# A change to a kernel

A Trainium2 kernel in Tile. Each change is traced through the code before it is run; then its result is given, and at the end why.

## The inputs

From the reference program:

~~~python
D_MODEL = 2048
BATCH = 1
SEQ = 256
DEPTH = 1
N_MEM = 256
HG_HEADS = 16
HG_KDIM = 128
HG_VDIM = 128
D_HG = HG_HEADS * HG_KDIM
D_HG_V = HG_HEADS * HG_VDIM
M2_HEADS = 32
M2_HEADDIM = 64
D_M2 = M2_HEADS * M2_HEADDIM
M2_GROUPS = 8
M2_DSTATE = 128
M2_CONV = 4
D_XBC = D_M2 + 2 * M2_GROUPS * M2_DSTATE
CHUNK = 64
XA_HEADS = 4
XA_HEADDIM = D_MODEL // XA_HEADS
D_FF = 5632
FFN_CONV = 3
NORM_EPS = 1e-6
M2_NORM_EPS = 1e-5
LB_FLOOR = 1e-30
IN_SPLITS = (D_HG, D_HG, D_HG_V, D_HG_V, D_M2, D_XBC, M2_HEADS, D_MODEL, D_MODEL)
N_IN = D_HG + D_HG + D_HG_V + D_HG_V + D_M2 + D_XBC + M2_HEADS + D_MODEL + D_MODEL
kernel_name = "hybrid_hgrn2_mamba2_gated_xattn_convglu"
_drawn_inputs = setup_inputs
def setup_inputs(seed: int = 0) -> dict:
    key = jax.random.key(seed)
    ks = jax.random.split(key, 32)
    L = DEPTH
    f32 = jnp.float32
    def nrm(k, shape, scale):
        return jax.random.normal(k, shape, f32) * scale
    dt0 = jnp.exp(jax.random.uniform(ks[8], (L, M2_HEADS), f32) * (math.log(0.1) - math.log(0.001))
                  + math.log(0.001))
    return {
        "x": nrm(ks[0], (BATCH, SEQ, D_MODEL), 1.0),
        "mem": nrm(ks[1], (BATCH, N_MEM, D_MODEL), 1.0),
        "mix_norm_g": 1.0 + nrm(ks[2], (L, D_MODEL), 0.02),
        "w_in": nrm(ks[3], (L, D_MODEL, N_IN), D_MODEL ** -0.5),
        "hg_lb_logits": 1.0 + nrm(ks[4], (L, D_HG), 0.3),
        "hg_norm_g": 1.0 + nrm(ks[5], (L, D_HG_V), 0.02),
        "m2_conv_w": nrm(ks[6], (L, M2_CONV, D_XBC), M2_CONV ** -0.5),
        "m2_conv_b": nrm(ks[7], (L, D_XBC), 0.02),
        "m2_dt_bias": dt0 + jnp.log(-jnp.expm1(-dt0)),
        "m2_A_log": jnp.log(jax.random.uniform(ks[9], (L, M2_HEADS), f32, 1.0, 16.0)),
        "m2_D": 1.0 + nrm(ks[10], (L, M2_HEADS), 0.1),
        "m2_norm_g": 1.0 + nrm(ks[11], (L, D_M2), 0.02),
        "w_branch_hg": nrm(ks[12], (L, D_HG_V, D_MODEL), D_HG_V ** -0.5),
        "w_branch_m2": nrm(ks[13], (L, D_M2, D_MODEL), D_M2 ** -0.5),
        "w_out": nrm(ks[14], (L, D_MODEL, D_MODEL), D_MODEL ** -0.5),
        "mem_norm_g": 1.0 + nrm(ks[15], (D_MODEL,), 0.02),
        "xa_norm_g": 1.0 + nrm(ks[16], (L, D_MODEL), 0.02),
        "xa_wq": nrm(ks[17], (L, D_MODEL, D_MODEL), D_MODEL ** -0.5),
        "xa_wkv": nrm(ks[18], (L, D_MODEL, 2 * D_MODEL), D_MODEL ** -0.5),
        "xa_wo": nrm(ks[19], (L, D_MODEL, D_MODEL), D_MODEL ** -0.5),
        "ffn_norm_g": 1.0 + nrm(ks[20], (L, D_MODEL), 0.02),
        "ffn_w_up": nrm(ks[21], (L, D_MODEL, 2 * D_FF), D_MODEL ** -0.5),
        "ffn_conv_w": nrm(ks[22], (L, FFN_CONV, D_FF), FFN_CONV ** -0.5),
        "ffn_conv_b": nrm(ks[23], (L, D_FF), 0.02),
        "ffn_w_down": nrm(ks[24], (L, D_FF, D_MODEL), D_FF ** -0.5),
        "final_norm_g": 1.0 + nrm(ks[25], (D_MODEL,), 0.02),
    }
def setup_inputs(seed=0):
    import zlib
    import numpy as np
    out = dict(_drawn_inputs(seed))
    spreads = {}
    factors = {'hg_norm_g': 5.746,
     'm2_conv_b': 4.096,
     'm2_norm_g': 6.069,
     'mem_norm_g': 8.0,
     'xa_norm_g': 8.0,
     'ffn_norm_g': 4.325,
     'ffn_conv_b': 6.233,
     'final_norm_g': 2.725}
    for name, (base, spread) in spreads.items():
        noise = np.random.default_rng([zlib.crc32(name.encode()), seed]).standard_normal(out[name].shape)
        drawn = base * np.exp(spread * noise) if base else spread * noise
        out[name] = __import__('jax').numpy.asarray(drawn.astype(out[name].dtype))
    for name, factor in factors.items():
        out[name] = (out[name] * factor).astype(out[name].dtype)
    return out
~~~

## The kernel

This version passes the check below. Parts that the changes do not touch are left out, as marked.

~~~python
from contextlib import ExitStack
import numpy as np
import concourse.bass as bass
import concourse.tile as tile
from concourse import mybir
from concourse._compat import with_exitstack
F32 = mybir.dt.float32
F32R = mybir.dt.float32r
I32 = mybir.dt.int32
U8 = mybir.dt.uint8
AF = mybir.ActivationFunctionType
ALU = mybir.AluOpType
# ... lines 13 to 15 left out
P = 128
T = 256
D = 2048
KD = D // P
FF = 5632
KF = FF // P
FP = 4
FPK = KF // FP
HEADS = 16
GROUPS = 8
EPS = 1e-6
M2_EPS = 1e-5
LN2 = 0.6931471805599453
LEVELS = (1, 2, 4, 8, 16, 32, 64)
PCOLS = {}
_off = 0
for _n, _w in (("mem_g", KD), ("mix_g", KD), ("xa_g", KD), ("ffn_g", KD), ("fin_g", KD),
               ("hg_g", KD), ("m2_g", KD), ("lb", KD), ("m2_cw", 128), ("m2_cb", 32),
               ("m2_d", KD), ("f_cw", KF * 3), ("f_cb", KF), ("dtb", 1), ("alog", 1)):
    PCOLS[_n] = (_off, _w)
    _off += _w
NPAR = _off
# ... lines 38 to 43 stand in the diff
def hybrid_trunk(ctx, tc, xT, memT, par, cst, msk, w_k0, w_ka, w_va, w_hg, w_hv, w_ghg, w_bhg, w_dt,
                 w_m2, w_gm2, w_bm2, w_out, w_q, w_o, w_up, w_dn, outT):
    nc = tc.nc
    V, S, G, PE = nc.vector, nc.scalar, nc.gpsimd, nc.tensor
    cp = ctx.enter_context(tc.tile_pool(name="cp", bufs=1))
    dp = ctx.enter_context(tc.tile_pool(name="dp", bufs=1, space=DRAM))
    big = ctx.enter_context(tc.tile_pool(name="big", bufs=1))
    wp = ctx.enter_context(tc.tile_pool(name="wp", bufs=3))
# ... lines 52 to 57 stand in the diff
            order += [w_hv[h // 4, i] for i in range(4)]
        order += [w_hg[h, i] for i in range(3)]
    order += [w_dt[0]] + [w_m2[0, i] for i in range(6)]
    for n in range(KD):
        order += [w_ghg[n], w_bhg[n]]
    for g in range(1, GROUPS):
        order += [w_m2[g, i] for i in range(6)]
    NF = 3
    order += [w_gm2[n] for n in range(NF)]
    for n in range(KD):
        if n + NF < KD:
            order.append(w_gm2[n + NF])
        order.append(w_bm2[n])
    order += [w_out[n] for n in range(KD)]
# ... lines 72 to 74 left out
    order += [w_up[c, i] for c in range(KF) for i in range(2)]
    order += [w_dn[n, i] for n in range(KD) for i in range(FP)]
    AHEAD = 2
    WB = 5
    ready = []
    state = {"issued": 0, "used": 0}
    def halves(w, c, d):
        raw, cols, parts = w
        half = (cols // 256) * 128
        a, b = (0, half) if c < half else (half, cols)
        if c == a:
            hi = wp.tile([P, 1024], F32R, name="hi", bufs=WB)
            lo = wp.tile([P, 1024], F32R, name="lo", bufs=WB)
            parts.append((a, b, hi, lo))
        _, _, hi, lo = parts[-1]
        S.copy(out=hi[:, c - a:d - a], in_=raw[:, c:d])
        V.tensor_tensor(out=lo[:, c - a:d - a], in0=raw[:, c:d],
                        in1=hi[:, c - a:d - a].bitcast(F32), op=ALU.subtract)
    def fetch(pool=wp, name="raw", bufs=3):
        src = order[state["issued"]]
        state["issued"] += 1
        w = (pool.tile([P, 2048], F32, name=name, bufs=bufs), src.shape[1], [])
        return src, w
    def issue():
        src, w = fetch()
        cols = w[1]
        nc.sync.dma_start(out=w[0][:, 0:cols], in_=src)
        half = (cols // 256) * 128
        halves(w, 0, half)
        halves(w, half, cols)
# ... lines 105 to 116 stand in the diff
    def weights():
        step()
        prefetch(1 + AHEAD)
        state["used"] += 1
        return viewer(ready.pop(0))
    def viewer(parts):
        def view(j, width):
            for a, b, hi, lo in parts:
                if a <= j * width < b:
# ... lines 126 to 150 stand in the diff
        for i in range(4):
            w = weights()
            for j in range(4):
                k = 4 * i + j
                wh, wl = w(j, 512)
# ... lines 156 to 164 stand in the diff
        S.copy(out=tmp, in_=ps[:, T:2 * T])
        V.tensor_tensor(out=out, in0=ps[:, 0:T], in1=tmp, op=ALU.add)
    def join_add(pool, ps, res, out):
        tmp = pool.tile([P, T], F32, name="jt", bufs=2)
        V.tensor_tensor(out=out, in0=ps[:, 0:T], in1=res, op=ALU.add)
        S.copy(out=tmp, in_=ps[:, T:2 * T])
        V.tensor_tensor(out=out, in0=out, in1=tmp, op=ALU.add)
    def split_scaled(dst, src, g):
        S.activation(out=dst[:, 0:T], in_=src, func=AF.Copy, scale=g)
        V.scalar_tensor_tensor(out=dst[:, T:2 * T], in0=src, scalar=g, in1=dst[:, 0:T].bitcast(F32),
                               op0=ALU.mult, op1=ALU.subtract)
    def split(dst, src):
        S.copy(out=dst[:, 0:T], in_=src)
        V.tensor_tensor(out=dst[:, T:2 * T], in0=src, in1=dst[:, 0:T].bitcast(F32), op=ALU.subtract)
    def rsqrt(out, ps, scale, eps_t):
        S.activation(out=out, in_=ps, func=AF.Ln, bias=eps_t, scale=scale)
        S.activation(out=out, in_=out, func=AF.Exp, scale=-0.5)
    def sumsq(pool, acc, src, first):
        if first:
            S.activation(out=acc, in_=src, func=AF.Square)
        else:
            sq = pool.tile([P, T], F32, name="sq", bufs=2)
            S.activation(out=sq, in_=src, func=AF.Square)
# ... lines 188 to 199 stand in the diff
    s2 = big.tile([P, KD, 512], F32R, name="s2")
    par_t = cp.tile([P, NPAR], F32, name="par_t")
    cst_t = cp.tile([P, CONSTW], F32, name="cst_t")
    msk_t = cp.tile([P, MASKW], U8, name="msk_t")
    ones = cp.tile([P, P], F32, name="ones")
    eps_t = cp.tile([P, 1], F32, name="eps_t")
    eps2_t = cp.tile([P, 1], F32, name="eps2_t")
    G.memset(ones, 1.0)
    G.memset(eps_t, EPS)
    G.memset(eps2_t, M2_EPS)
    def pc(name, i=0, n=1):
        o, _ = PCOLS[name]
        return par_t[:, o + i:o + i + n]
    eye = cst_t[:, 0:P]
    smask = cst_t[:, P:P + T]
    tri = cst_t[:, P + T:P + T + P]
    eyeb = cst_t[:, P + T + P:CONSTW]
    kT_d = dp.tile([P, KD, T], F32, name="kT_d")
    h2_d = dp.tile([P, KD, T], F32, name="h2_d")
    cum_d = dp.tile([32, T], F32, name="cum_d")
    r_mc = cp.tile([P, 2], F32, name="r_mc")
    with tc.tile_pool(name="st", bufs=1) as st:
        mraw = st.tile([P, KD, T], F32, name="mraw")
        xraw = big.tile([P, KD, T], F32, name="h")
        mski = st.tile([P, MASKW], I32, name="mski")
        macc = st.tile([P, T], F32, name="macc")
        xacc = st.tile([P, T], F32, name="xacc")
        r_mb = st.tile([P, T], F32, name="r_mb")
        r_xb = st.tile([P, T], F32, name="r_xb")
        nc.scalar.dma_start(out=par_t[:, 0:8 * KD], in_=par[:, 0:8 * KD])
# ... lines 230 to 236 stand in the diff
        def first_block(k, raw):
            split_scaled(s1[:, k, :], mraw[:, k, :], pc("mem_g", k))
            hi = wp.tile([P, 1024], F32R, name="hi", bufs=WB)
            lo = wp.tile([P, 1024], F32R, name="lo", bufs=WB)
            for c, d in ((0, W // 2), (W // 2, W)) if k < 2 else ((0, W),):
                S.copy(out=hi[:, c:d], in_=raw[:, c:d])
                V.tensor_tensor(out=lo[:, c:d], in0=raw[:, c:d], in1=hi[:, c:d].bitcast(F32),
# ... lines 244 to 252 stand in the diff
            if kk == 0:
                for k in range(2):
                    nc.sync.dma_start(out=mraw[:, k, :], in_=memT[:, k, :])
                    nc.sync.dma_start(out=raw[:, k * W:(k + 1) * W],
                                      in_=w_k0[kk, :, k * W:(k + 1) * W])
            else:
                nc.sync.dma_start(out=mraw[:, 2 * kk:2 * kk + 2, :], in_=memT[:, 2 * kk:2 * kk + 2, :])
                nc.sync.dma_start(out=raw, in_=w_k0[kk])
            for i in range(2):
# ... lines 262 to 292 stand in the diff
                    split(s2[:, k, :], u)
            kt = st.tile([P, T], F32, name="kt", bufs=2)
            join(st, ps, kt)
            V.tensor_tensor(out=kt, in0=kt, in1=r_mb, op=ALU.mult)
            nc.sync.dma_start(out=kT_d[:, n, :], in_=kt)
        V.tensor_copy(out=msk_t, in_=mski)
        lb = st.tile([P, 4, KD], F32, name="lb")
        V.tensor_tensor(out=lb[:, 0], in0=pc("lb", 0, KD), in1=pc("lb", 0, KD), op=ALU.subtract)
        S.activation(out=lb[:, 0], in_=lb[:, 0], func=AF.Exp)
        V.reciprocal(out=lb[:, 1], in_=lb[:, 0])
        V.tensor_tensor(out=lb[:, 0], in0=lb[:, 0], in1=lb[:, 1], op=ALU.mult)
        V.tensor_tensor(out=lb[:, 1], in0=lb[:, 0], in1=lb[:, 0], op=ALU.subtract)
        qsc = cp.tile([P, KD], F32, name="qsc")
        V.tensor_scalar(out=qsc, in0=lb[:, 1], scalar1=-(P ** -0.5), scalar2=P ** -0.5,
                        op0=ALU.mult, op1=ALU.add)
        V.tensor_scalar(out=lb[:, 2], in0=lb[:, 1], scalar1=1e-30, scalar2=2.0 ** 60,
                        op0=ALU.max, op1=ALU.mult)
        S.activation(out=lb[:, 3], in_=lb[:, 2], func=AF.Ln)
        lnl = cp.tile([P, KD], F32, name="lnl")
        nlnl = cp.tile([P, KD], F32, name="nlnl")
        V.tensor_scalar(out=lnl, in0=lb[:, 3], scalar1=-60.0 * LN2, scalar2=None, op0=ALU.add)
        V.tensor_scalar(out=nlnl, in0=lnl, scalar1=-1.0, scalar2=None, op0=ALU.mult)
    pm = big.tile([P, KD, T], F32, name="h")
    mx = ctx.enter_context(ExitStack())
    mp = mx.enter_context(tc.tile_pool(name="mp", bufs=1))
# ... lines 318 to 320 left out
    ones_r = mp.tile([P, P], F32R, name="ones_r")
    V.tensor_copy(out=ones_r, in_=ones)
# ... lines 323 to 326 left out
        S.activation(out=w, in_=x, func=AF.Exp, scale=-1.0)
        S.activation(out=w, in_=w, func=AF.Ln, bias=1.0)
    def free(t, off, dims):
        return bass.AP(t.tensor, t.offset + off, [list(t.ap[0])] + [list(d) for d in dims])
    vtok = {}
    def hg_project(h):
        if h % 4 == 0:
            ps = project_tok(s2)
            v = mp.tile([P, 2, 512], F32, name="vc", bufs=2)
            for g in range(2):
                S.copy(out=v[:, g, :], in_=ps[g])
            vtok["v"] = v
        v = vtok["v"]
        kq = mp.tile([P, 2, T], F32, name="kq", bufs=2)
        zz = mp.tile([P, 2, T], F32, name="sz", bufs=2)
        ps = project(s2)
        tmp = mp.tile([P, T], F32, name="jt", bufs=2)
        S.activation(out=tmp, in_=ps[:, T:2 * T], func=AF.Copy, scale=qsc[:, h:h + 1])
        V.scalar_tensor_tensor(out=kq[:, 1, :], in0=ps[:, 0:T], scalar=qsc[:, h:h + 1], in1=tmp,
                               op0=ALU.mult, op1=ALU.add)
        ps = project(s2)
        join(mp, ps, zz[:, 0, :])
        ps = project(s2)
        join(mp, ps, zz[:, 1, :])
        return kq, zz, v
    def hg_scan(h, kq, zz, v):
        hv = (h % 4) * P
        w = mp.tile([P, 3, T], F32, name="w", bufs=1)
        S.activation(out=w[:, 0:2, :], in_=zz, func=AF.Abs)
        S.activation(out=w[:, 2, :], in_=zz[:, 0, :], func=AF.Abs, bias=nlnl[:, h:h + 1])
        softplus_neg_abs(w, w, absolute=True)
        lf = mp.tile([P, T], F32, name="lf", bufs=1)
        V.tensor_scalar(out=lf, in0=zz[:, 0, :], scalar1=lnl[:, h:h + 1], scalar2=0.0,
                        op0=ALU.max, op1=ALU.min)
        V.tensor_tensor(out=lf, in0=lf, in1=w[:, 0, :], op=ALU.subtract)
        V.tensor_tensor(out=lf, in0=lf, in1=w[:, 2, :], op=ALU.add)
        bb = mp.tile([P, 2, T], F32, name="bb", bufs=1)
        V.tensor_tensor_scan(out=bb[:, 1, :], data0=smask, data1=lf, initial=0.0,
                             op0=ALU.mult, op1=ALU.add)
        S.mul(out=bb[:, 0, :], in_=bb[:, 1, :], mul=-1.0)
        t = mp.tile([P, T], F32, name="t", bufs=1)
# ... lines 368 to 374 stand in the diff
        ql = mp.tile([P, T // B, B + B // 2], F32, name="ql", bufs=1)
        q1 = ql[:, :, B:B + B // 2]
        S.copy(out=ql[:, :, 0:B], in_=kq[:, 1, :].rearrange("p (b t) -> p b t", t=B))
        S.activation(out=q1, in_=free(lf, 1, [(B, T // B), (2, B // 2)]), func=AF.Exp)
        e = [mp.tile([P, 3, T], F32, name=f"e{j}", bufs=1) for j in range(2)]
        lev = {hw: e[i // 3][:, i % 3, :] for i, hw in enumerate(LEVELS[1:])}
        for j in range(2):
            for hw in LEVELS[1 + 3 * j:4 + 3 * j]:
                nb = T // (2 * hw)
                V.tensor_tensor(out=lev[hw].rearrange("p (n c i) -> p n c i", c=2, i=hw),
                                in0=free(bb, 0, [(2 * hw, nb), (T + hw, 2), (1, hw)]),
                                in1=free(bb, hw - 1, [(2 * hw, nb), (T, 2), (0, hw)]),
                                op=ALU.subtract)
            S.activation(out=e[j], in_=e[j], func=AF.Exp)
        ec = mp.tile([P, T], F32, name="ec", bufs=1)
        S.activation(out=ec[:, 0:P], in_=bb[:, 0, 0:P], func=AF.Exp, bias=bb[:, 1, P - 1:P])
        S.activation(out=ec[:, P:T], in_=bb[:, 1, P:T], func=AF.Exp)
        yield True
        V.tensor_tensor(out=q1, in0=q1, in1=free(kq, T + 1, [(B, T // B), (2, B // 2)]), op=ALU.mult)
        for hw in LEVELS[1:]:
            nb = T // (2 * hw)
            ev = lev[hw].rearrange("p (n c i) -> p n c i", c=2, i=hw)
            V.tensor_tensor(out=ev, in0=ev, in1=free(kq, 0, [(2 * hw, nb), (T + hw, 2), (1, hw)]),
# ... lines 398 to 418 stand in the diff
        V.copy_predicated(out=sm[:, :, 1:B:2], mask=free(msk_t, 1, [(0, 2), (2, B // 2)]),
                          data=l0[:, :, B:W1])
        for i in range(1, SMALL):
# ... lines 422 to 462 stand in the diff
        V.scalar_tensor_tensor(out=so, in0=so, scalar=pc("hg_g", h), in1=r,
                               op0=ALU.mult, op1=ALU.mult)
        split(yh[:, h, :], so)
    yh = big.tile([P, KD, 512], F32R, name="s1")
    for h in range(HEADS):
        background.append(hg_scan(h, *hg_project(h)))
    dt_tok = cp.tile([P, 2, 32], F32, name="dt_tok")
    cum_tok = cp.tile([P, 2, 32], F32, name="cum_tok")
    def m2_dt():
        ps = project(s2)
        raw = mp.tile([P, T], F32, name="t", bufs=1)
        join(mp, ps, raw)
        V.tensor_scalar(out=raw[0:32], in0=raw[0:32], scalar1=pc("dtb")[0:32], scalar2=None,
                        op0=ALU.add)
        w = mp.tile([P, T], F32, name="lf", bufs=1)
        softplus_neg_abs(raw[0:32], w[0:32])
        V.scalar_tensor_tensor(out=raw[0:32], in0=raw[0:32], scalar=0.0, in1=w[0:32],
                               op0=ALU.max, op1=ALU.add)
        an = mp.tile([P, 1], F32, name="sq", bufs=1)
        S.activation(out=an[0:32], in_=pc("alog")[0:32], func=AF.Exp)
        V.tensor_scalar(out=w[0:32], in0=raw[0:32], scalar1=an[0:32], scalar2=-1.0,
# ... lines 484 to 497 stand in the diff
    def m2_chunk(g, i):
        return 2 * g + i if i < 2 else (16 + g if i == 2 else 24 + g)
    def m2_project(g):
        sz = mp.tile([P, 6, T], F32, name="sz", bufs=2)
        cb = mp.tile([P, 4, T], F32, name="vc", bufs=2)
        nc.sync.dma_start(out=cb, in_=cum_d[4 * g:4 * g + 4, :].partition_broadcast(P))
        for i in range(4):
            c = m2_chunk(g, i)
            ps = project(s2)
            raw = mp.tile([P, T], F32, name="t", bufs=1)
            join(mp, ps, raw)
            o = sz[:, i, :]
            S.activation(out=o, in_=raw, func=AF.Identity, bias=pc("m2_cb", c),
                         scale=pc("m2_cw", 4 * c + 3))
            for s in range(1, 4):
                V.scalar_tensor_tensor(out=o[:, s:T], in0=raw[:, 0:T - s],
# ... lines 514 to 518 left out
        return sz, cb
    def m2_scan(g, sz, cb):
        S.activation(out=sz, in_=sz, func=AF.Silu)
        lm = [mp.tile([P, 2, 3 * P], F32, name=f"e{j}", bufs=1) for j in range(2)]
        for j in range(4):
            hd = 4 * g + j
            l = lm[j // 2][:, j % 2, :]
            S.activation(out=l[:, 0:T], in_=cb[:, j, :], func=AF.Relu, scale=-1.0,
                         bias=cum_tok[:, 0, hd:hd + 1])
            S.activation(out=l[:, T:3 * P], in_=cb[:, j, P:T], func=AF.Relu, scale=-1.0,
                         bias=cum_tok[:, 1, hd:hd + 1])
        for j in range(2):
            S.activation(out=lm[j], in_=lm[j], func=AF.Exp, scale=-1.0)
        yield True
# ... lines 533 to 540 stand in the diff
                        in1=free(tri, 0, [(0, 2), (1, P)]), op=ALU.mult)
        S.copy(out=cbm[:, P:T], in_=ps[:, P:T])
        for j in range(2):
            V.tensor_tensor(out=lm[j], in0=lm[j], in1=free(cbm, 0, [(0, 2), (1, 3 * P)]),
                            op=ALU.mult)
# ... lines 546 to 552 stand in the diff
                        in0=tp.rearrange("p (q h c) -> p q h c", q=2, c=64),
                        in1=free(dt_tok, 4 * g, [(32, 2), (1, 4), (0, 64)]), op=ALU.mult)
        yield True
        yp = pm_.tile([P, 512], F32, name="misc")
# ... lines 557 to 565 stand in the diff
            V.scalar_tensor_tensor(out=y[:, i, :], in0=sz[:, i, :], scalar=pc("m2_d", 2 * g + i),
                                   in1=yp[:, i * T:(i + 1) * T], op0=ALU.mult, op1=ALU.add)
        V.tensor_tensor(out=y, in0=y, in1=sz[:, 4:6, :], op=ALU.mult)
        sq = mp.tile([P, 2, T], F32, name="bb", bufs=1)
        S.activation(out=sq, in_=y, func=AF.Square)
        V.tensor_tensor(out=sq[:, 0, :], in0=sq[:, 0, :], in1=sq[:, 1, :], op=ALU.add)
        yield True
# ... lines 573 to 579 stand in the diff
            V.scalar_tensor_tensor(out=y[:, i, :], in0=y[:, i, :], scalar=pc("m2_g", 2 * g + i),
                                   in1=r, op0=ALU.mult, op1=ALU.mult)
            split(ym[:, 2 * g + i, :], y[:, i, :])
    def gate(pool_tag, bufs):
        ps = project(s2)
        z = mp.tile([P, T], F32, name="r", bufs=1)
        join(mp, ps, z)
        s = mp.tile([P, T], F32, name=pool_tag, bufs=bufs)
        S.activation(out=s, in_=z, func=AF.Sigmoid)
        return s
    m2_dt()
    scan = m2_scan(0, *m2_project(0))
    for n in range(KD):
        sg = gate("gs", NF + 1)
        if n == KD - 2:
            background.append(scan)
        ps = project(yh)
        t = mp.tile([P, T], F32, name="t", bufs=1)
        join(mp, ps, t)
        V.tensor_tensor(out=pm[:, n, :], in0=t, in1=sg, op=ALU.mult)
    ym = big.tile([P, KD, 512], F32R, name="s1")
    for g in range(1, GROUPS):
        background.append(m2_scan(g, *m2_project(g)))
    sgs = [gate("gs", NF + 1) for n in range(NF)]
    for n in range(KD):
        if n + NF < KD:
            sgs.append(gate("gs", NF + 1))
        ps = project(ym)
        t = mp.tile([P, T], F32, name="t", bufs=1)
        join(mp, ps, t)
        V.tensor_tensor(out=t, in0=t, in1=sgs[n], op=ALU.mult)
        V.tensor_tensor(out=pm[:, n, :], in0=pm[:, n, :], in1=t, op=ALU.add)
# ... lines 612 to 619 left out
    u2 = big.tile([P, KD, 512], F32R, name="s1")
    acc = ap.tile([P, T], F32, name="acc", bufs=1)
    for n in range(KD):
        if n % 2 == 0:
            xr = ap.tile([P, 2, T], F32, name="xr", bufs=2)
            nc.sync.dma_start(out=xr, in_=xT[:, n:n + 2, :])
        ps = project(mg)
        join_add(ap, ps, xr[:, n % 2, :], h1[:, n, :])
        split_scaled(u2[:, n, :], h1[:, n, :], pc("xa_g", n))
        sumsq(ap, acc, h1[:, n, :], n == 0)
    r_qc = ap.tile([P, 2], F32, name="r_qc")
    col_rsqrt(r_qc, acc)
    qs_c = ap.tile([P, 2], F32, name="qs_c")
    V.tensor_scalar(out=qs_c, in0=r_qc, scalar1=512.0 ** -0.5, scalar2=None, op0=ALU.mult)
    m2s = big.tile([P, KD, 512], F32R, name="s2")
    pTs = []
    def attend(h, qT, kT):
        yield True
# ... lines 638 to 646 stand in the diff
            V.tensor_reduce(out=mxv[:, 0:1], in_=pr, axis=AX.X, op=ALU.max)
            V.tensor_scalar(out=mxv[:, 1:2], in0=mxv[:, 0:1], scalar1=qs_c[:, g:g + 1],
                            scalar2=-1.0, op0=ALU.mult, op1=ALU.mult)
            S.activation(out=pr, in_=pr, func=AF.Exp, bias=mxv[:, 1:2],
                         scale=qs_c[:, g:g + 1], accum_out=mxv[:, 2:3])
            V.reciprocal(out=mxv[:, 3:4], in_=mxv[:, 2:3])
            V.tensor_scalar(out=pr, in0=pr, scalar1=mxv[:, 3:4], scalar2=None, op0=ALU.mult)
            prs.append(pr)
        yield True
        pT = ap.tile([P, 2, 512], F32R, name="pT", bufs=4)
# ... lines 657 to 663 stand in the diff
            V.tensor_tensor(out=pT[:, :, T + g * P:T + (g + 1) * P], in0=tv, in1=hi.bitcast(F32),
                            op=ALU.subtract)
        pTs.append(pT)
    def weigh(h, v):
# ... lines 668 to 675 stand in the diff
            if c == 1:
                yield True
    for h in range(4):
        kr = ap.tile([P, 4, T], F32, name="kr", bufs=1)
        nc.sync.dma_start(out=kr, in_=kT_d[:, 4 * h:4 * h + 4, :])
        kT = ap.tile([P, 4, 512], F32R, name="kH", bufs=2)
        S.copy(out=kT[:, :, 0:T], in_=kr)
        V.tensor_tensor(out=kT[:, :, T:2 * T], in0=kr, in1=kT[:, :, 0:T].bitcast(F32),
                        op=ALU.subtract)
        qT = ap.tile([P, 4, 512], F32R, name="qT", bufs=1)
        for c in range(4):
            k = 4 * h + c
            if c % 2 == 0:
                mr = ap.tile([P, 2, T], F32, name="xr", bufs=2)
# ... lines 690 to 693 left out
            split(qT[:, c, :], q)
            split_scaled(m2s[:, k, :], mr[:, c % 2, :], pc("mem_g", k))
        background.append(attend(h, qT, kT))
    oh = big.tile([P, KD, 512], F32R, name="s1")
    for h in range(4):
        ps = project_tok(m2s)
# ... lines 700 to 705 left out
        background.append(weigh(h, v))
    drain()
    u3 = big.tile([P, KD, 512], F32R, name="s2")
    acc = ap.tile([P, T], F32, name="acc", bufs=1)
    for n in range(KD):
        ps = project(oh)
# ... lines 712 to 714 left out
        sumsq(ap, acc, h1[:, n, :], n == 0)
    r_f = cp.tile([P, T], F32, name="r_f")
    row_rsqrt(ap, r_f, acc)
    xp.close()
    fp = ctx.enter_context(tc.tile_pool(name="fp", bufs=1))
    ha = fp.tile([P, KF - 24, 512], F32R, name="ha")
    hb = big.tile([P, 8, 512], F32R, name="h")
    hc = big.tile([P, KD, 512], F32R, name="s1")
    hid = [ha[:, i, :] for i in range(KF - 24)] + [hc[:, i, :] for i in range(KD)] \
        + [hb[:, i, :] for i in range(8)]
    for c in range(KF):
        ps = project(u3)
        g = fp.tile([P, T], F32, name="g", bufs=1)
        join(fp, ps, g)
        V.tensor_tensor(out=g, in0=g, in1=r_f, op=ALU.mult)
        gc = fp.tile([P, T], F32, name="gc", bufs=2)
        S.activation(out=gc, in_=g, func=AF.Identity, bias=pc("f_cb", c), scale=pc("f_cw", 3 * c + 2))
# ... lines 732 to 735 left out
        S.activation(out=gc, in_=gc, func=AF.Gelu)
        V.tensor_tensor(out=gc, in0=gc, in1=r_f, op=ALU.mult)
        ps = project(u3)
        up = fp.tile([P, T], F32, name="up", bufs=1)
        join(fp, ps, up)
        V.tensor_tensor(out=gc, in0=gc, in1=up, op=ALU.mult)
        split(hid[c], gc)
    h3 = big.tile([P, KD, T], F32, name="s2")
    acc = fp.tile([P, T], F32, name="acc")
    for n in range(KD):
        last = n == KD - 1
        hr = fp.tile([P, T], F32, name="hr", bufs=2)
        nc.sync.dma_start(out=hr, in_=h2_d[:, n, :])
# ... lines 749 to 760 stand in the diff
        else:
            join_add(fp, ps, hr, t)
        if n == 1:
            with tc.tile_critical():
                nc.scalar.preload_act_table_set("natural_log_exp_and_others")
                sq = fp.tile([P, T], F32, name="sq", bufs=2)
                S.activation(out=sq, in_=t, func=AF.Square)
            V.tensor_tensor(out=acc, in0=acc, in1=sq, op=ALU.add)
        elif not last:
            sumsq(fp, acc, t, n == 0)
        else:
            sq = fp.tile([P, T], F32, name="sq", bufs=2)
# ... lines 773 to 780 stand in the diff
        V.tensor_tensor(out=h3[:, n:n + m, :], in0=h3[:, n:n + m, :],
                        in1=free(r_f, 0, [(0, m), (1, T)]), op=ALU.mult)
        (nc.sync, nc.scalar)[i % 2].dma_start(out=outT[:, n:n + m, :], in_=h3[:, n:n + m, :])
        n += m
def _cols(w):
    k, n = w.shape
    return np.ascontiguousarray(
        w.reshape(k // P, P, n // P, P).transpose(2, 1, 0, 3)).reshape(n // P, P, k)
def _toks(w):
    k, n = w.shape
    return np.ascontiguousarray(
        w.reshape(4, k // (4 * P), P, n // 512, 512).transpose(3, 0, 2, 1, 4)
    ).reshape(n // 512, 4, P, 2048)
# ... lines 794 to 797 left out
def _layout(inp):
# ... lines 799 to 810 left out
    k0 = ka[:NS].reshape(NS, P, KD // 2, 2, P).transpose(2, 1, 3, 0, 4)
    up = _cols(inp["ffn_w_up"][0])
    dn = inp["ffn_w_down"][0].reshape(FP, FPK, P, KD, P).transpose(3, 0, 2, 1, 4)
# ... lines 814 to 828 left out
    put("f_cw", inp["ffn_conv_w"][0].T.reshape(KF, P, 3).transpose(1, 0, 2).reshape(P, KF * 3))
# ... lines 830 to 834 left out
    cst[:, 0:P] = np.eye(P, dtype=f)
# ... lines 836 to 839 left out
    cst[:, P + T + P:] = np.tile(np.eye(B, dtype=f), (P // B, 1))
    s, t = (i % B)[:, None], np.arange(B)[None, :]
    msk = np.concatenate([(s // (2 * w) == t // (2 * w)) & (s % (2 * w) < w) & (t % (2 * w) >= w)
                          for w in LEVELS[:SMALL]], 1).astype(np.int32)
    return {
        "xT": _tokens(inp["x"]), "memT": _tokens(inp["mem"]), "par": par, "cst": cst, "msk": msk,
        "w_k0": np.ascontiguousarray(k0).reshape(KD // 2, P, 2 * NS * P), "w_ka": ka[NS:], "w_va": _toks(wkv[:, D:]),
# ... lines 847 to 851 left out
        "w_up": np.stack([up[:KF], up[KF:]], 1),
        "w_dn": np.ascontiguousarray(dn).reshape(KD, FP, P, FPK * P),
    }
def kernel(**inputs):
    import concourse.bacc as _bacc
    from concourse.bass_utils import run_bass_kernel_spmd as _run
    arrays = _layout({k: np.asarray(v) for k, v in inputs.items()})
    nc = _bacc.Bacc("TRN2", target_bir_lowering=False, num_devices=1)
    args, feed = [], {}
    for name, a in arrays.items():
        feed[f"in_{name}"] = np.ascontiguousarray(a)
        args.append(nc.dram_tensor(f"in_{name}", a.shape, mybir.dt.from_np(a.dtype),
                                   kind="ExternalInput").ap())
    out = nc.dram_tensor("outT", (P, KD, T), F32, kind="ExternalOutput").ap()
    with tile.TileContext(nc) as tc:
        hybrid_trunk(tc, *args, out)
    r = _run(nc, [feed], core_ids=[0])
    return np.asarray(r.results[0]["outT"]).transpose(2, 1, 0).reshape(1, T, D)
~~~

## The check

Each version is built for the chip and then run in the instruction-level simulator with its race detector on. The run must end, and the outputs must be finite and agree with the reference within bounds. A version can fail by a data race, a semaphore race, a deadlock, NaN or inf, wrong values, a read of memory that it has not written, or a refusal by the build. The simulator fills memory that was never written with NaN and refuses most reads of bytes that still belong to an earlier tile. Tile gives a tile its slot at its first write; tiles of one tag take their slots in the order in which the code first writes them, while other ready work may be reordered; a deadlock over slots is found when the kernel is built. The race detector takes semaphore waits and drains, with what follows from them, as order. Queue order serves between TensorE's matmuls and transposes, except in the row-tile case below; on another engine it does not order a compute instruction's write after an earlier compute instruction's read, whatever the distance. It also counts as data races, when nothing orders them, two engines on one PSUM bank and 32-partition quadrant, reads included; two matmuls from different row tiles of one tiling mode into one bank and quadrant; and two Pool instructions in which different Q7 cores both read or both write the same 16 partitions, the cores being counted from each operand's start partition. A wait on an engine's compute instruction covers its earlier compute instructions. Most reads of SBUF or PSUM bytes last written under another tensor's name are refused, padding included.

## Change 1, to the kernel above

~~~diff
--- before.py
+++ after.py
@@ -38,6 +38,7 @@
 SMALL = 5
 B = 32
 NS = 6
+PIN = []
 MASKW = SMALL * B
 CONSTW = P + T + P + B
 @with_exitstack
@@ -52,6 +53,12 @@
     pj = ctx.enter_context(tc.tile_pool(name="pj", bufs=4, space=PSUM))
     pl = ctx.enter_context(tc.tile_pool(name="pl", bufs=2, space=PSUM))
     pm_ = ctx.enter_context(tc.tile_pool(name="pmisc", bufs=2, space=PSUM))
+    def mm(*args, **kwargs):
+        ins = PE.matmul(*args, **kwargs)
+        if PIN:
+            tc.keep_in_program_order(ins)
+    def tp_(*args):
+        PE.transpose(*args)
     order = [w_ka[n] for n in range(KD - NS)]
     for h in range(HEADS):
         if h % 4 == 0:
@@ -105,12 +112,17 @@
         ready.append(w[2])
     background = []
     def step():
+        PIN.append(1)
         for gen in list(background):
             if next(gen, False) is False:
                 background.remove(gen)
+        PIN.pop()
     def drain():
         while background:
             step()
+    def pause(n):
+        for _ in range(n):
+            yield True
     def prefetch(ahead):
         while state["issued"] < min(state["used"] + ahead, len(order)):
             issue()
@@ -126,25 +138,23 @@
                     o = j * width - a
                     return hi[:, o:o + width], lo[:, o:o + width]
         return view
-    def hl_pair(ps, wh, wl, hl, first, last):
-        if last:
-            PE.matmul(ps[:, 0:T], lhsT=wl, rhs=hl[:, 0:T], start=False, stop=False)
-            PE.matmul(ps, lhsT=wh, rhs=hl, start=first, stop=True)
-        else:
-            PE.matmul(ps, lhsT=wh, rhs=hl, start=first, stop=False)
-            PE.matmul(ps[:, 0:T], lhsT=wl, rhs=hl[:, 0:T], start=False, stop=False)
-    def mm_pair(ps, w, j, hl, first, last):
-        hl_pair(ps, *w(j, P), hl, first, last)
+    def hl_run(ps, parts, first, last):
+        n = len(parts) - 1
+        for i, (wh, _, hl) in enumerate(parts):
+            mm(ps, lhsT=wh, rhs=hl, start=first and i == 0, stop=False)
+        for i, (_, wl, hl) in enumerate(parts):
+            mm(ps[:, 0:T], lhsT=wl, rhs=hl[:, 0:T], start=False, stop=last and i == n)
+    def mm_run(ps, w, items, first, last):
+        hl_run(ps, [(*w(j, P), hl) for j, hl in items], first, last)
     def mm_three(ps, w, j, hl, first, last):
         wh, wl = w(j, P)
-        PE.matmul(ps[:, 0:T], lhsT=wh, rhs=hl[:, 0:T], start=first, stop=False)
-        PE.matmul(ps[:, 0:T], lhsT=wh, rhs=hl[:, T:2 * T], start=False, stop=False)
-        PE.matmul(ps[:, 0:T], lhsT=wl, rhs=hl[:, 0:T], start=False, stop=last)
+        mm(ps[:, 0:T], lhsT=wh, rhs=hl[:, 0:T], start=first, stop=False)
+        mm(ps[:, 0:T], lhsT=wh, rhs=hl[:, T:2 * T], start=False, stop=False)
+        mm(ps[:, 0:T], lhsT=wl, rhs=hl[:, 0:T], start=False, stop=last)
     def project(hl):
         w = weights()
         ps = pj.tile([P, 512], F32, name="proj")
-        for k in range(KD):
-            mm_pair(ps, w, k, hl[:, k, :], k == 0, k == KD - 1)
+        mm_run(ps, w, [(k, hl[:, k, :]) for k in range(KD)], True, True)
         return ps
     def project_tok(hl):
         ps = [pj.tile([P, 512], F32, name="proj") for _ in range(2)]
@@ -156,9 +166,9 @@
                 for g in range(2):
                     x1 = hl[:, k, g * P:(g + 1) * P]
                     x2 = hl[:, k, T + g * P:T + (g + 1) * P]
-                    PE.matmul(ps[g], lhsT=x1, rhs=wh, start=(k == 0), stop=False)
-                    PE.matmul(ps[g], lhsT=x1, rhs=wl, start=False, stop=False)
-                    PE.matmul(ps[g], lhsT=x2, rhs=wh, start=False, stop=(k == KD - 1))
+                    mm(ps[g], lhsT=x1, rhs=wh, start=(k == 0), stop=False)
+                    mm(ps[g], lhsT=x1, rhs=wl, start=False, stop=False)
+                    mm(ps[g], lhsT=x2, rhs=wh, start=False, stop=(k == KD - 1))
         return ps
     def join(pool, ps, out):
         tmp = pool.tile([P, T], F32, name="jt", bufs=2)
@@ -188,12 +198,12 @@
             V.tensor_tensor(out=acc, in0=acc, in1=sq, op=ALU.add)
     def row_rsqrt(pool, out, acc):
         ps = pm_.tile([P, 512], F32, name="misc")
-        PE.matmul(ps[:, 0:T], lhsT=ones, rhs=acc, start=True, stop=True)
+        mm(ps[:, 0:T], lhsT=ones, rhs=acc, start=True, stop=True)
         rsqrt(out, ps[:, 0:T], 1.0 / D, eps_t)
     def col_rsqrt(out, acc):
         ps = pm_.tile([P, 512], F32, name="misc")
         for g in range(2):
-            PE.matmul(ps[:, g:g + 1], lhsT=acc[:, g * P:(g + 1) * P], rhs=ones[:, 0:1],
+            mm(ps[:, g:g + 1], lhsT=acc[:, g * P:(g + 1) * P], rhs=ones[:, 0:1],
                       start=True, stop=True)
         rsqrt(out, ps[:, 0:2], 1.0 / D, eps_t)
     s1 = big.tile([P, KD, 512], F32R, name="s1")
@@ -230,7 +240,7 @@
         nc.scalar.preload_act_table_set("natural_log_exp_and_others")
         wps = pm_.tile([P, 512], F32, name="misc")
         for _ in range(8):
-            PE.matmul(wps[:, 0:P], lhsT=ones, rhs=ones, start=True, stop=True)
+            mm(wps[:, 0:P], lhsT=ones, rhs=ones, start=True, stop=True)
         pss = [pj.tile([P, 512], F32, name="proj") for _ in range(4)] \
             + [pl.tile([P, 512], F32, name="lev") for _ in range(NS - 4)]
         W = NS * P
@@ -244,9 +254,9 @@
                                 op=ALU.subtract)
             sumsq(st, macc, mraw[:, k, :], k == 0)
             return hi, lo
-        def product(n, k, hi, lo):
+        def column(n, k):
             c = slice(n * P, (n + 1) * P)
-            hl_pair(pss[n], hi[:, c], lo[:, c], s1[:, k, :], k == 0, k == KD - 1)
+            return parts[k][0][:, c], parts[k][1][:, c], s1[:, k, :]
         parts = {}
         for kk in range(KD // 2):
             raw = st.tile([P, 2 * W], F32, name="raw0", bufs=4)
@@ -262,31 +272,33 @@
                 k = 2 * kk + i
                 parts[k] = first_block(k, raw[:, i * W:(i + 1) * W])
                 if k < KD - 4:
-                    for n in range(NS):
-                        product(n, k, *parts[k])
+                    cols = [column(n, k) for n in range(NS)]
+                    for n, (wh, _, hl) in enumerate(cols):
+                        mm(pss[n], lhsT=wh, rhs=hl, start=k == 0, stop=False)
+                    for n, (_, wl, hl) in enumerate(cols):
+                        mm(pss[n][:, 0:T], lhsT=wl, rhs=hl[:, 0:T], start=False, stop=False)
         for n in range(NS):
-            for k in range(KD - 4, KD):
-                product(n, k, *parts[k])
+            hl_run(pss[n], [column(n, k) for k in range(KD - 4, KD)], False, True)
         prefetch(AHEAD)
         for n in range(KD):
             ps = pss[n] if n < len(pss) else project(s1)
             if n == 0:
                 row_rsqrt(st, r_mb, macc)
                 col_rsqrt(r_mc, macc)
-            if 4 <= n < 8:
-                k = 4 * n - 16
-                nc.sync.dma_start(out=xraw[:, k:k + 4, :], in_=xT[:, k:k + 4, :])
+            if n == 0:
+                for k in range(0, KD, 4):
+                    nc.sync.dma_start(out=xraw[:, k:k + 4, :], in_=xT[:, k:k + 4, :])
             if n == 8:
                 nc.sync.dma_start(out=par_t[:, 8 * KD:NPAR], in_=par[:, 8 * KD:NPAR])
                 nc.sync.dma_start(out=cst_t, in_=cst)
                 nc.sync.dma_start(out=mski, in_=msk)
-            if 5 <= n < 9:
-                for k in range(4 * n - 20, 4 * n - 16):
+            if NS <= n < NS + 4:
+                for k in range(4 * (n - NS), 4 * (n - NS) + 4):
                     sumsq(st, xacc, xraw[:, k, :], k == 0)
-            if n == 8:
+            if n == 10:
                 row_rsqrt(st, r_xb, xacc)
-            if n >= 8:
-                for k in (2 * n - 16, 2 * n - 15):
+            if n >= 10:
+                for k in range((n - 10) * KD // 6, (n - 9) * KD // 6):
                     u = st.tile([P, T], F32, name="u", bufs=2)
                     V.scalar_tensor_tensor(out=u, in0=xraw[:, k, :], scalar=pc("mix_g", k),
                                            in1=r_xb, op0=ALU.mult, op1=ALU.mult)
@@ -368,7 +380,7 @@
         V.scalar_tensor_tensor(out=t, in0=zz[:, 0, :], scalar=0.0, in1=w[:, 0, :],
                                op0=ALU.max, op1=ALU.add)
         S.activation(out=kq[:, 0, :], in_=t, func=AF.Exp, scale=-1.0)
-        so = mp.tile([P, T], F32, name="so", bufs=2)
+        so = mp.tile([P, T], F32, name="ho", bufs=4)
         V.scalar_tensor_tensor(out=so, in0=zz[:, 1, :], scalar=0.0, in1=w[:, 1, :],
                                op0=ALU.min, op1=ALU.subtract)
         S.activation(out=so, in_=so, func=AF.Exp)
@@ -398,21 +410,36 @@
                             op=ALU.mult)
         ecv = ec.rearrange("p (c i) -> p c i", c=2)
         V.tensor_tensor(out=ecv, in0=ecv, in1=free(kq, 0, [(T + P, 2), (1, P)]), op=ALU.mult)
-        yield True
+        yield from pause(2)
         a = ab[h % 2]
         lp = pl.tile([P, 512], F32, name="lev")
+        ep = pl.tile([P, 512], F32, name="lev")
         W1 = B + B // 2
+        o32 = 2 * W1 + 2 * (SMALL - 1) * B
+        o64 = o32 + 2 * B
+        mm(ep[:, 0:P], lhsT=ec[:, 0:P], rhs=ec[:, P:T], start=True, stop=True)
+        for g in range(2):
+            t0 = g * P
+            mm(lp[g * 2 * B:(g + 1) * 2 * B, o64:o64 + 2 * B],
+                      lhsT=lev[64][:, t0:t0 + 2 * B], rhs=lev[64][:, t0 + 2 * B:t0 + 4 * B],
+                      start=True, stop=True)
+        for g in range(2):
+            for s0 in (0, 2 * B):
+                t0 = g * P + s0
+                mm(lp[s0:s0 + B, o32 + g * B:o32 + (g + 1) * B], lhsT=lev[32][:, t0:t0 + B],
+                          rhs=lev[32][:, t0 + B:t0 + 2 * B], start=True, stop=True)
         for g in range(2):
             for blk in range(P // B):
                 t0 = g * P + blk * B
-                PE.matmul(lp[blk * B:(blk + 1) * B, g * W1:(g + 1) * W1], lhsT=kq[:, 0, t0:t0 + B],
+                mm(lp[blk * B:(blk + 1) * B, g * W1:(g + 1) * W1], lhsT=kq[:, 0, t0:t0 + B],
                           rhs=ql[:, t0 // B, :], start=True, stop=True)
             for i, hw in enumerate(LEVELS[1:SMALL]):
                 o = 2 * W1 + (2 * i + g) * B
                 for blk in range(P // B):
                     t0 = g * P + blk * B
-                    PE.matmul(lp[blk * B:(blk + 1) * B, o:o + B], lhsT=lev[hw][:, t0:t0 + B],
+                    mm(lp[blk * B:(blk + 1) * B, o:o + B], lhsT=lev[hw][:, t0:t0 + B],
                               rhs=lev[hw][:, t0:t0 + B], start=True, stop=True)
+        S.copy(out=a[:, P:2 * P], in_=ep[:, 0:P])
         sm = mp.tile([P, 2, B], F32, name="sm", bufs=1)
         l0 = lp[:, 0:2 * W1].rearrange("p (g t) -> p g t", g=2)
         V.tensor_tensor(out=sm, in0=l0[:, :, 0:B], in1=free(eyeb, 0, [(0, 2), (1, B)]), op=ALU.mult)
@@ -422,41 +449,30 @@
             o = 2 * W1 + 2 * (i - 1) * B
             V.copy_predicated(out=sm, mask=free(msk_t, i * B, [(0, 2), (1, B)]),
                               data=lp[:, o:o + 2 * B].rearrange("p (g t) -> p g t", g=2))
-        yield True
-        ps = pm_.tile([P, 512], F32, name="misc")
+        for s0 in (0, 2 * B):
+            rows = slice(s0, s0 + B)
+            V.tensor_copy(out=free(a[rows, :], s0 + B, [(2 * P, 2), (1, B)]),
+                          in_=lp[rows, o32:o64].rearrange("p (g t) -> p g t", g=2))
         for g in range(2):
-            for s0 in (0, 2 * B):
-                t0 = g * P + s0
-                PE.matmul(ps[s0:s0 + B, g * B:(g + 1) * B], lhsT=lev[32][:, t0:t0 + B],
-                          rhs=lev[32][:, t0 + B:t0 + 2 * B], start=True, stop=True)
-            t0 = g * P
-            PE.matmul(ps[0:2 * B, P + 2 * g * B:P + 2 * (g + 1) * B],
-                      lhsT=lev[64][:, t0:t0 + 2 * B], rhs=lev[64][:, t0 + 2 * B:t0 + 4 * B],
-                      start=True, stop=True)
-        PE.matmul(ps[:, T:3 * P], lhsT=ec[:, 0:P], rhs=ec[:, P:T], start=True, stop=True)
+            V.tensor_copy(out=a[0:2 * B, 2 * g * P + 2 * B:2 * g * P + 4 * B],
+                          in_=lp[g * 2 * B:(g + 1) * 2 * B, o64:o64 + 2 * B])
         for blk in range(P // B):
             rows = slice(blk * B, (blk + 1) * B)
             V.tensor_copy(out=free(a[rows, :], blk * B, [(2 * P, 2), (1, B)]), in_=sm[rows])
-        for s0 in (0, 2 * B):
-            rows = slice(s0, s0 + B)
-            V.tensor_copy(out=free(a[rows, :], s0 + B, [(2 * P, 2), (1, B)]),
-                          in_=ps[rows, 0:2 * B].rearrange("p (g t) -> p g t", g=2))
-        V.tensor_copy(out=free(a[0:2 * B, :], 2 * B, [(2 * P, 2), (1, 2 * B)]),
-                      in_=ps[0:2 * B, P:T].rearrange("p (g t) -> p g t", g=2))
-        S.copy(out=a[:, P:2 * P], in_=ps[:, T:3 * P])
-        yield True
+        gap = 3 if h + 1 < HEADS else 2
+        yield from pause(gap)
         ps = pm_.tile([P, 512], F32, name="misc")
-        PE.matmul(ps[:, 0:T], lhsT=v[:, 0, hv:hv + P], rhs=a[:, 0:T], start=True, stop=False)
-        PE.matmul(ps[:, P:T], lhsT=v[:, 1, hv:hv + P], rhs=a[:, T:3 * P], start=False, stop=True)
+        mm(ps[:, 0:T], lhsT=v[:, 0, hv:hv + P], rhs=a[:, 0:T], start=True, stop=False)
+        mm(ps[:, P:T], lhsT=v[:, 1, hv:hv + P], rhs=a[:, T:3 * P], start=False, stop=True)
         V.tensor_tensor(out=so, in0=ps[:, 0:T], in1=so, op=ALU.mult)
         sq = mp.tile([P, T], F32, name="sq", bufs=1)
         S.activation(out=sq, in_=so, func=AF.Square)
         sqs = mp.tile([P, 2 * T], F32R, name="sqs", bufs=1)
         split(sqs, sq)
-        yield True
+        yield from pause(gap)
         ps = pm_.tile([P, 512], F32, name="misc")
         for i in range(2):
-            PE.matmul(ps[:, 0:T], lhsT=ones_r, rhs=sqs[:, i * T:(i + 1) * T], start=(i == 0),
+            mm(ps[:, 0:T], lhsT=ones_r, rhs=sqs[:, i * T:(i + 1) * T], start=(i == 0),
                       stop=(i == 1))
         r = mp.tile([P, T], F32, name="r", bufs=1)
         rsqrt(r, ps[:, 0:T], 1.0 / P, eps_t)
@@ -484,14 +500,14 @@
                         op0=ALU.mult, op1=ALU.mult)
         one = mp.tile([P, T], F32, name="ec", bufs=1)
         V.memset(one[0:32], 1.0)
-        cum = mp.tile([P, T], F32, name="so", bufs=2)
+        cum = mp.tile([P, T], F32, name="ho", bufs=4)
         V.tensor_tensor_scan(out=cum[0:32], data0=one[0:32], data1=w[0:32], initial=0.0,
                              op0=ALU.mult, op1=ALU.add)
         nc.sync.dma_start(out=cum_d, in_=cum[0:32])
         ps = pm_.tile([P, 512], F32, name="misc")
         for g in range(2):
-            PE.transpose(ps[:, 32 * g:32 * g + 32], raw[0:32, g * P:(g + 1) * P], eye[0:32, 0:32])
-            PE.transpose(ps[:, 64 + 32 * g:96 + 32 * g], cum[0:32, g * P:(g + 1) * P],
+            tp_(ps[:, 32 * g:32 * g + 32], raw[0:32, g * P:(g + 1) * P], eye[0:32, 0:32])
+            tp_(ps[:, 64 + 32 * g:96 + 32 * g], cum[0:32, g * P:(g + 1) * P],
                          eye[0:32, 0:32])
         V.tensor_copy(out=dt_tok, in_=ps[:, 0:64].rearrange("p (g h) -> p g h", g=2))
         V.tensor_copy(out=cum_tok, in_=ps[:, 64:128].rearrange("p (g h) -> p g h", g=2))
@@ -533,8 +549,8 @@
         yield True
         bm, cm = sz[:, 2, :], sz[:, 3, :]
         ps = pm_.tile([P, 512], F32, name="misc")
-        PE.matmul(ps[:, 0:T], lhsT=bm[:, 0:P], rhs=cm, start=True, stop=True)
-        PE.matmul(ps[:, T:3 * P], lhsT=bm[:, P:T], rhs=cm[:, P:T], start=True, stop=True)
+        mm(ps[:, 0:T], lhsT=bm[:, 0:P], rhs=cm, start=True, stop=True)
+        mm(ps[:, T:3 * P], lhsT=bm[:, P:T], rhs=cm[:, P:T], start=True, stop=True)
         cbm = ab[g % 2]
         own = [(2 * P, 2), (1, P)]
         V.tensor_tensor(out=free(cbm, 0, own), in0=free(ps, 0, own),
@@ -546,7 +562,7 @@
         tp = pl.tile([P, 512], F32, name="lev")
         for q in range(2):
             for i in range(2):
-                PE.transpose(tp[:, q * T + i * P:q * T + (i + 1) * P],
+                tp_(tp[:, q * T + i * P:q * T + (i + 1) * P],
                              sz[:, i, q * P:(q + 1) * P], eye)
         xd = mp.tile([P, 2, T], F32, name="bb", bufs=1)
         V.tensor_tensor(out=xd.rearrange("p q (h c) -> p q h c", c=64),
@@ -557,9 +573,9 @@
         for j in range(4):
             rows = slice(64 * (j % 2), 64 * (j % 2) + 64)
             o = (j // 2) * T
-            PE.matmul(yp[rows, o:o + T], lhsT=xd[:, 0, 64 * j:64 * j + 64], rhs=lm[j // 2][:, j % 2, 0:T],
+            mm(yp[rows, o:o + T], lhsT=xd[:, 0, 64 * j:64 * j + 64], rhs=lm[j // 2][:, j % 2, 0:T],
                       start=True, stop=False)
-            PE.matmul(yp[rows, o + P:o + T], lhsT=xd[:, 1, 64 * j:64 * j + 64],
+            mm(yp[rows, o + P:o + T], lhsT=xd[:, 1, 64 * j:64 * j + 64],
                       rhs=lm[j // 2][:, j % 2, T:3 * P], start=False, stop=True)
         y = mp.tile([P, 2, T], F32, name="kq", bufs=2)
         for i in range(2):
@@ -573,7 +589,7 @@
         if g + 1 < GROUPS:
             yield True
         ps = pm_.tile([P, 512], F32, name="misc")
-        PE.matmul(ps[:, 0:T], lhsT=ones, rhs=sq[:, 0, :], start=True, stop=True)
+        mm(ps[:, 0:T], lhsT=ones, rhs=sq[:, 0, :], start=True, stop=True)
         r = mp.tile([P, T], F32, name="r", bufs=1)
         rsqrt(r, ps[:, 0:T], 1.0 / T, eps2_t)
         for i in range(2):
@@ -638,9 +654,8 @@
         prs = []
         for g in range(2):
             ps = pm_.tile([P, 512], F32, name="misc")
-            for c in range(4):
-                hl_pair(ps, qT[:, c, g * P:(g + 1) * P], qT[:, c, T + g * P:T + (g + 1) * P],
-                        kT[:, c, :], c == 0, c == 3)
+            hl_run(ps, [(qT[:, c, g * P:(g + 1) * P], qT[:, c, T + g * P:T + (g + 1) * P],
+                         kT[:, c, :]) for c in range(4)], True, True)
             pr = ap.tile([P, T], F32, name="pr", bufs=2)
             join(ap, ps, pr)
             mxv = ap.tile([P, 4], F32, name="mxv", bufs=2)
@@ -657,7 +672,7 @@
         for g in range(2):
             tp = pl.tile([P, 512], F32, name="lev")
             for m in range(2):
-                PE.transpose(tp[:, m * P:(m + 1) * P], prs[g][:, m * P:(m + 1) * P], eye)
+                tp_(tp[:, m * P:(m + 1) * P], prs[g][:, m * P:(m + 1) * P], eye)
             tv = tp[:, 0:T].rearrange("p (m t) -> p m t", m=2)
             hi = pT[:, :, g * P:(g + 1) * P]
             S.copy(out=hi, in_=tv)
@@ -668,8 +683,8 @@
         for c in range(4):
             cs = slice(c * P, (c + 1) * P)
             ps = pm_.tile([P, 512], F32, name="misc")
-            for m in range(2):
-                hl_pair(ps, v[:, 2 * m, cs], v[:, 2 * m + 1, cs], pTs[h][:, m, :], m == 0, m == 1)
+            hl_run(ps, [(v[:, 2 * m, cs], v[:, 2 * m + 1, cs], pTs[h][:, m, :]) for m in range(2)],
+                   True, True)
             o = ap.tile([P, T], F32, name="o", bufs=2)
             join(ap, ps, o)
             split(oh[:, 4 * h + c, :], o)
@@ -749,12 +764,12 @@
         ps = pj.tile([P, 512], F32, name="proj")
         for i in range(FP):
             w = weights()
-            for j in range(FPK):
-                k = i * FPK + j
-                if last:
+            ks = range(i * FPK, (i + 1) * FPK)
+            if last:
+                for j, k in enumerate(ks):
                     mm_three(ps, w, j, hid[k], k == 0, k == KF - 1)
-                else:
-                    mm_pair(ps, w, j, hid[k], k == 0, k == KF - 1)
+            else:
+                mm_run(ps, w, [(j, hid[k]) for j, k in enumerate(ks)], i == 0, i == FP - 1)
         t = fp.tile([P, T], F32, name="gc", bufs=2)
         if last:
             V.tensor_tensor(out=t, in0=ps[:, 0:T], in1=hr, op=ALU.add)
@@ -773,8 +788,8 @@
             S.activation(out=sq, in_=t, func=AF.Square)
         V.tensor_scalar(out=h3[:, n, :], in0=t, scalar1=pc("fin_g", n), scalar2=None, op0=ALU.mult)
     ps = pm_.tile([P, 512], F32, name="misc")
-    PE.matmul(ps[:, 0:T], lhsT=ones, rhs=acc, start=True, stop=False)
-    PE.matmul(ps[:, 0:T], lhsT=ones, rhs=sq, start=False, stop=True)
+    mm(ps[:, 0:T], lhsT=ones, rhs=acc, start=True, stop=False)
+    mm(ps[:, 0:T], lhsT=ones, rhs=sq, start=False, stop=True)
     rsqrt(r_f, ps[:, 0:T], 1.0 / D, eps_t)
     n = 0
     for i, m in enumerate((1, 1, 2, 2, 2, 2, 2, 2, 2)):
~~~

### Trace

1. Hunks, in order.
- `PIN`, `mm`, `tp_`: matmul wrapper; matmuls traced inside `step()` also call `tc.keep_in_program_order(ins)`; transposes never do.
- `step`, `pause`: a flag around the generators; `pause(n)` yields n times.
- `hl_run`, `mm_run`: all `wh` products first, then all `wl` products; one `proj` bank.
- `project_tok`, `row_rsqrt`, `col_rsqrt`, warm-up: renames.
- First block: `column`, six banks `pss`; order of wh/wl.
- x loads at n == 0; sums at n = 6..9; `r_xb` at n == 10; `s2` filled at n = 10..15.
- `hg_scan`: tag `so` (2) becomes `ho` (4); `lp` also takes levels 32 and 64; new `ep` of tag `lev`; yields stretched by `pause`.
- `m2_dt`: `cum` on `ho`. m2, attention and down projection: wrappers and run order.

2. `hl_run` groups. In `project`, k = 0 gives `start=True` over all 512 columns; k = 1..15 accumulate over 512; then sixteen `wl` products add to columns 0:256. Every bit is set before any `start=False` write, so nothing overwrites. Columns 256:512 never see `stop=True`. The Trainium skill's PSUM page says `last_mm` acts as 0x0, and the bits are unaffected. Values equal the old sum reordered.

3. First block. For k = 0, six full writes with `start=True`, each to its own bank (4 `proj` + 2 `lev`), then six `wl`. k = 1..11 continue. `hl_run(pss[n], ..., False, True)` adds k = 12..15 without a start. `parts[12..15]` keep 4 of 5 `hi`/`lo` slots. `column` reads `parts` only when called, after `parts = {}`. Closed.

4. Down projection. `mm_run(..., i == 0, i == FP - 1)`: one start per n, at i = 0, over the full width; i = 1..3 accumulate over 11 blocks each. The last n keeps `mm_three`, whose only read columns are 0:T.

5. Weight slots. Three weights in flight need 6 halves against `WB = 5`. Does the sixth half's wait close a cycle, since its release needs products of the first weight? Those products need only halves 1 and 2, already placed; releasing the `lo` of half 1 later (within the wl run) delays but adds no dependence on half 6. Closed.

6. x path. DMAs at n = 0 write all 16 blocks of `xraw`. Sums: n = 6 takes k = 0..3, n = 9 takes 12..15. n = 10 makes `r_xb`. The fill ranges `(n - 10) * KD // 6`: 0-2, 2-5, 5-8, 8-10, 10-13, 13-16, which cover 0..15 once. `mix_g` is in columns loaded by the early `par` DMA. Closed.

7. `lp` columns. W1 = 48; levels end at 96 + 256 = 352 = `o32`; `o64` = 416; last column 416 + 64 = 480 ≤ 512. Level 32 writes rows 0-31 and 64-95, columns 352:416; the copies read exactly those rows. Level 64 writes rows 0-63 for g = 0 and 64-127 for g = 1; the copy reads `lp[g * 2 * B:(g + 1) * 2 * B, o64:...]` into `a[0:64, 64:128]` and `a[0:64, 320:384]`, the old destinations. Is a Vector copy from partition 64 to partition 0 over 64 rows acceptable? Input and output starts are quadrant starts; the Trainium skill's vector page treats a start quadrant that differs from the earlier instructions' as a hold, and the hang needs two SBUF inputs. No unwritten byte is read.

8. Bits and tiles in `lp`. All products are single, `start=True, stop=True`, so cleared bits harm no sum. Contraction spans 128 partitions everywhere, so there is one row tile; the outputs differ in column tile only. Vector alone reads `lp`, ScalarE alone reads `ep`, in another bank; Tile orders same-bank pairs.

9. Slots of `lev`. `lp` and `ep` are written and read within one segment, with no yield between. Two slots suffice; `ep` merely takes its slot first.

10. Generator timing. Per head: step 1 `ql`, `e`, `ec`; step 2 multiplies; step 4 level products; step 7 `v` products and `sqs`; step 10 final. Heads follow at 3 steps (7 for multiples of four). At head h's step 10: h+1 is at 7, h+2 at 4, h+3 at 1, oldest first. `ho`: four live, and h finishes ahead of h+3's write. `ql`, `e0`, `e1`, `ec` (one slot): h reads at step 4 ahead of h+1's step 1. `kq` (2): h's step 4 falls in h+2's first `weights()`, before `kq` of h+2 is written. `ab[h % 2]`: read at 7, rewritten at 10. `sqs`: h reads at 10 before h+1 writes at 7. All close.

11. Tail. Head 15 has gap 2: products at 4, `v` at 6, final at 8. Steps: `m2_dt` 1, `m2_project(0)`, six weights by `order`, gives 2..7, `gate` at n = 0 gives 8, before `project(yh)` reads `yh[:, 15]`. Head 14 finishes at its step 10, head 15's step 7. Closed, with no spare step.

12. `sqs` in the tail: head 15 writes it at step 6, head 14 reads its own at head 15's step 7. Is that a cycle on one slot? Head 14's `ones_r` products need `sqs` of 14 and products traced earlier, not `sqs` of 15; the head 15 `v` product ahead of them does not need it either. The write waits and proceeds.

13. `m2_dt`'s `one` takes `ec` while head 15's `ec` is still read at steps 2 and 4. Could keeping the step-4 product in order close a loop through `one`, `cum` and the transposes? The transposes and projections are not kept, so between kept products there is no such edge. A wider reading of `keep_in_program_order` would put the transposes ahead and deadlock; the Trainium skill does not say, so this stays a residual risk.

14. Space: `ho` adds 2048 bytes. Big 81,920; `wp` 24,576 + 40,960 = 65,536; `cp` about 6,624. `mp`: vc 8192, sz 12288, kq 4096, jt 2048, w 3072, lf 1024, bb 2048, t 1024, ho 4096, ql 1536, e 6144, ec 1024, sm 256, sq 1024, sqs 2048, r 1024, gs 4096, ones_r 512 make 55,552; `ab`, whose lines are left out, at 3072 gives 58,624. Sum 212,704 against about 212,800. It fits by about 100 bytes, narrowly, and the omitted line matters.

15. Weighing. No printed line yields a wrong value, unwritten read or unordered access. The riskiest new access is the level-64 copy from rows 64-127, closed by the matching `lp[g * 2 * B:(g + 1) * 2 * B, o64:o64 + 2 * B]` product. Residual risks are the slim space margin and the ordering call in step 13. The forecast is a pass.

Verdict before the run: it passes the check (chance of passing: 73 in 100).

### Result

The version passed the check. It also gave the right result on a Trainium2 chip.

## Why change 1 passed

A near version deadlocked:

~~~text
DeadlockException: Deadlock detected!
Tile hi_5957 (needed by I-5959, InstTensorCopy from kernel.py::94) is waiting for a slot of tag 'hi' (without tag= or offset=, a tile's tag is its name) of pool 'wp' (bufs=5); all of that tag's slots are held by hi_5709, hi_5713, hi_5874, hi_5878, hi_5953.
Tile ec_5928 (needed by I-5929, InstMemset from kernel.py::497) is waiting for a slot of tag 'ec' (without tag= or offset=, a tile's tag is its name) of pool 'mp' (bufs=1); all of that tag's slots are held by ec_5869.
[cut]
~~~

From that version to this one:

~~~diff
--- before.py
+++ after.py
@@ -39,4 +39,5 @@
 B = 32
 NS = 6
+PIN = []
 MASKW = SMALL * B
 CONSTW = P + T + P + B
@@ -54,7 +55,9 @@
     pm_ = ctx.enter_context(tc.tile_pool(name="pmisc", bufs=2, space=PSUM))
     def mm(*args, **kwargs):
-        tc.keep_in_program_order(PE.matmul(*args, **kwargs))
+        ins = PE.matmul(*args, **kwargs)
+        if PIN:
+            tc.keep_in_program_order(ins)
     def tp_(*args):
-        tc.keep_in_program_order(PE.transpose(*args))
+        PE.transpose(*args)
     order = [w_ka[n] for n in range(KD - NS)]
     for h in range(HEADS):
@@ -110,7 +113,9 @@
     background = []
     def step():
+        PIN.append(1)
         for gen in list(background):
             if next(gen, False) is False:
                 background.remove(gen)
+        PIN.pop()
     def drain():
         while background:
~~~

The easiest place to break is the `ec` slot (bufs=1) at the hand-over to `m2_dt`. Head 15's first segment writes `ec` during `m2_dt`'s `weights()`. Its last reader, `mm(ep[:, 0:P], lhsT=ec[:, 0:P], ...)`, is traced only three steps later. Meanwhile `one = mp.tile([P, T], F32, name="ec", bufs=1)` needs that slot, `cum` needs `one`, and two of the four transposes read `cum`.

The near version passed both the transposes and every matmul to `tc.keep_in_program_order`. The transposes, traced earlier, then had to precede the level product, which must run before `ec` is released: a cycle. The message fits: `ec_5928`, needed by I-5929, an InstMemset, waits while `ec_5869` holds the slot. `ec_5869` is likely head 15's. `hi_5957` waiting for one of five halves is likely a consequence, as stalled projections release none; the message is cut.

Here `if PIN:` keeps only matmuls traced inside `step()`, and `tp_` calls `PE.transpose(*args)` alone. Head 15's product can therefore run ahead of the transposes that read `cum`. The rule is in the message (a tile waits until its tag's slot is released) and in the code's order; how the ordering call works inside is not printed.

The trace in hindsight. The forecast was right. Step 13 decided it: "The transposes and projections are not kept" is the true reason. Its aside that putting the transposes ahead would "deadlock" is what the near version's run shows.

One aside is false. Step 11 ends "with no spare step", but `project(yh)` begins with `w = weights()`, which runs step 9 before its first product, so one step was spare. That step's conclusion stands.

Recounted: segments at 1, 2, 4, 7, 10; head 15 at 4, 6, 8; `lp` ending at column 480; the total of 212,704 bytes.

Step 14 rested on a guess for `ab`, whose lines are left out; the build settles that the kernel fits, not the margin. Step 13's doubt about the ordering call is settled for this kernel. Step 5 closed the `hi` halves without weighing ordered products; step 13 supplied that.

To carry over. When a change forces program order on some TensorE instructions, check for each single-slot tag whether an instruction ordered earlier needs a new tile whose slot is released only by one ordered later. Include the hand-over where another routine reuses the tag, as `one` reuses `ec`.
